# A change to a kernel

A Trainium2 kernel in raw Bass. Each change is traced through the code before it is run; then its result is given, and at the end why.

## The inputs

From the reference program:

~~~python
D_MODEL = 1024
BATCH = 1
SEQ = 256
DEPTH = 2
CTX_LEN = 256
GRID_W = 64
N_MOD = 6
CONV_DIM = 512
CONV_K = 31
MLA_HEADS = 8
Q_LORA = 384
KV_LORA = 256
QK_NOPE = 64
QK_ROPE = 32
V_HEAD = 64
QK_HEAD = QK_NOPE + QK_ROPE
AXIS_PAIRS = QK_ROPE // 4
ROPE_THETA = 10000.0
SOFTMAX_SCALE = 1.0 / math.sqrt(QK_HEAD)
Q_BLOCK = 128
GMLP_DIM = 512
GMLP_GROUPS = 8
GMLP_GROUP_DIM = GMLP_DIM // GMLP_GROUPS
CHUNK = 128
N_BRANCH = 3
COL_Q = 2 * CONV_DIM
COL_KV = COL_Q + Q_LORA
COL_KR = COL_KV + KV_LORA
COL_GM = COL_KR + QK_ROPE
COL_GATE = COL_GM + 2 * GMLP_DIM
IN_DIM = COL_GATE + N_BRANCH * D_MODEL
D_FF = 2816
N_EXPERTS = 8
TOP_K = 2
D_FF_EXPERT = 3584
MOE_BLOCK = 128
N_DENSE_LAYERS = (DEPTH + 1) // 2
N_MOE_LAYERS = DEPTH // 2
RMS_EPS = 1e-6
LN_EPS = 1e-5
kernel_name = "hybrid_conv_mla_gmlp_moe_dit"
~~~

The reference program's inputs, by name, type and shape:

~~~text
x: float32 [1, 256, 1024]
c: float32 [1, 1024]
ctx: float32 [1, 256, 1024]
c_ctx: float32 [1024]
w_mod: float32 [2, 1024, 6144]
b_mod: float32 [2, 6144]
norm_g: float32 [2, 4, 1024]
w_in: float32 [2, 1024, 5792]
b_gate: float32 [2, 3072]
conv_dw: float32 [2, 31, 512]
conv_db: float32 [2, 512]
conv_ln_g: float32 [2, 512]
conv_ln_b: float32 [2, 512]
w_conv_out: float32 [2, 512, 1024]
q_norm_g: float32 [2, 384]
w_uq: float32 [2, 384, 768]
kv_norm_g: float32 [2, 256]
w_ukv: float32 [2, 256, 1024]
w_attn_out: float32 [2, 512, 1024]
gmlp_ln_g: float32 [2, 512]
gmlp_ln_b: float32 [2, 512]
w_spatial: float32 [2, 8, 128, 128]
b_spatial: float32 [2, 8, 128]
w_gmlp_out: float32 [2, 512, 1024]
w_out: float32 [2, 1024, 1024]
ffn_w13: float32 [1, 1024, 5632]
ffn_w2: float32 [1, 2816, 1024]
router_w: float32 [1, 1024, 8]
moe_w13: float32 [1, 8, 1024, 7168]
moe_w2: float32 [1, 8, 3584, 1024]
~~~

## The kernel

This version passes the check below. Parts that the changes do not touch are left out, as marked.

~~~python
from contextlib import ExitStack
import numpy as np
import concourse.bass as bass
from concourse import mybir
F32 = mybir.dt.float32
F32R = mybir.dt.float32r
I32 = mybir.dt.int32
U32 = mybir.dt.uint32
ACT = mybir.ActivationFunctionType
ALU = mybir.AluOpType
AX = mybir.AxisListType
P = 128
D = 1024
KD = D // P
LAT = 256
TOK = 512
LAYERS = 2
HEADS = 8
QK_HEAD = 96
NOPE = 64
VH = 64
CONV = 512
TAPS = 31
PAD = TAPS // 2
GATES = 3
FF = 2816
FF_TILES = FF // P
FF_GROUPS = (8, 8, 6)
EXPERTS = 8
FFE = 3584
SLOTS = 128
CH = 1024
RAW = 4
SPLIT = 3
TAPS_CA = (5, 5, 5, 5)
TAPS_UNIT = (2, 3)
TAPS_GV = 5
SCALE = QK_HEAD ** -0.5
RMS_EPS = 1e-6
LN_EPS = 1e-5
PARAMS = (("b_mod", 48), ("norm_g", 32), ("b_gate", 24), ("conv_dw", 4 * TAPS), ("conv_db", 4),
          ("conv_ln_g", 4), ("conv_ln_b", 4), ("q_norm_g", 3), ("kv_norm_g", 2), ("gmlp_ln_g", 4),
          ("gmlp_ln_b", 4))
PCOL = {}
NPAR = 0
# ... lines 46 to 48 left out
NB = 7
HN = FFE // NB
KQ = HN // P
STEPS = []
for _q in range(1, NB + 1):
    STEPS += [("a", _q, 0), ("turn", _q - 1, 0)]
    if _q == 1:
        STEPS.append(("scatter", 0, 0))
    STEPS.append(("g", _q, 0))
    if _q == 1:
        STEPS.append(("scatter", 0, 1))
    STEPS += [("w2", _q - 1, 0), ("w2", _q - 1, 1)]
STEPS.insert(STEPS.index(("a", NB - 1, 0)), ("gather", 0, 0))
def parts_of(kind):
    return {"a": 2, "g": 2, "w2": 1}.get(kind, 0)
ECHUNKS = [(*_s, _p) for _s in STEPS for _p in range(parts_of(_s[0]))]
EPRE = 4
EFIRST = ECHUNKS.index(("a", NB, 0, 0))
ECH = KD // 2 * HN
EN = 6 * NB
ERAW = 6
ESPLIT = 6
BLOCKS_MIN, BLOCKS_MAX = 4, 11
BLOCKS = BLOCKS_MAX + 1
RC = 468
VECS = 6
MOD_START = 2 * KD
MOD_A = 3
MOD_B = 8
MODS = [(L, g, k) for L in range(LAYERS) for g in range(VECS) for k in range(KD)]
MOD_COL = 256
# ... lines 80 to 126 left out
CHUNK, ACC, PART = plan()
XLO_0 = 8 + 5 + 4 + 4 + 8 + 8 + FF_TILES
SQ_ALL = 2 * (KD + 5 + 4 + 4 + KD + KD) + KD
def stored(c):
    return (c - EFIRST) % EN
class Counts:
    def __init__(self):
        self.n = {}
    def next(self, s, k=1):
        self.n[s] = self.n.get(s, 0) + k
        return self.n[s]
def build(nc, A, out):
    with ExitStack() as ctx:
        at = [16512]
        def place(name, shape, dt, where=None):
            size = 4 * int(np.prod(shape[1:]))
            if where is None:
                where = at[0]
                at[0] += (size + 31) // 32 * 32
            return nc.alloc_sbuf_tensor_at(name, shape, dt, offset=where)
        def sem(name):
            return ctx.enter_context(nc.semaphore(name))
# ... lines 149 to 197 left out
        UPW = 4 * 2 * (LAT + 2 * PAD) * 4
# ... lines 199 to 206 left out
        V = place("V", [P, 4, HEADS * VH], F32, w1 + 16384)
# ... lines 208 to 228 left out
        ah_at = base + 4 * CH * (RAW + 2 * SPLIT)
        assert ring_a[4] + 4 * ECH <= ah_at and u0 == ah_at + 4 * 4 * ECH
        eraw = [place(f"eraw{i}", [P, ECH], F32, w) for i, w in
                enumerate([ah_at + 4 * ECH * i for i in range(4)] + ring_c[7:9])]
# ... lines 233 to 240 left out
        at[0] = ring_a[4] + 4 * ECH + 4 * HN
        rw = place("rw", [P, KD, EXPERTS], F32)
        rrp = place("rrp", [P, 2, BLOCKS], F32)
        wtp = place("wtp", [P, 2, BLOCKS + 1], F32)
        ids_f = place("ids_f", [P, BLOCKS], F32)
        ids_i = place("ids_i", [P, BLOCKS], I32)
        niter_i = place("niter_i", [P, 1], I32)
        assert at[0] <= ah_at, (at[0], ah_at)
        U = rc[:, 0:128]
        tri = rc[:, 128:400].rearrange("p (b c) -> p b c", b=17)
        eid16, thr16, roff16 = rc[:, 400:416], rc[:, 416:432], rc[:, 432:448]
        blk, idx8 = rc[:, 448:448 + BLOCKS], rc[:, 460:468]
        at[0] = ring_c[8] + 4 * ECH
# ... lines 254 to 274 left out
        before = place("before", [P, 17], F32)
# ... lines 276 to 283 left out
        S = place("S", [P, 2, SLOTS], F32, wsT_at)
# ... lines 285 to 288 left out
        def ftok(t, k, nk=1):
            return hres[:, k:k + nk, LAT + t * P:LAT + (t + 1) * P]
        ps = [ctx.enter_context(nc.psum_tensor(f"bank{i}", [P, 512], F32)) for i in range(8)]
        acc_bank = ps[0:2]
        STAT, MISC = ps[2], ps[3]
        sc_bank = ps[4:6]
        TB = ps[6]
# ... lines 296 to 348 left out
        e_lo = sem("e_lo")
        e_used = sem("e_used")
# ... lines 351 to 359 left out
        niter_ready = sem("niter_ready")
# ... lines 361 to 371 left out
        y_hi = sem("y_hi")
        y_lo = sem("y_lo")
        sct_psum = sem("sct_psum")
# ... lines 375 to 378 left out
        def p_(L, name, i=0, n=1):
            c = PCOL[name] + i
            return par[L][:, c:c + n]
        def streams(n):
            return [(0, LAT, 0)] + ([(LAT, TOK, 1)] if n == TOK else [])
        def live(L):
            return TOK if L < LAYERS - 1 else LAT
        def mod_bank(v):
            return (STAT if 2 <= v < VECS else sc_bank[v % 2])[:, 0:256]
        def column_bank(v):
            return STAT if 2 <= v < VECS else MISC
        UNITS = {L: [(j, h, t) for j in range(4) for h in range(2) for t in range(live(L) // P)]
                 for L in range(LAYERS)}
        def pair_units(L):
            return len(UNITS[L]) // 4
        def query_pair(L, s):
            j, r = divmod(s + 3, pair_units(L))
            if s == 0:
                return 0
            return j if r == 0 and 1 <= j < 4 else None
        def output_pair(L, s):
            j, r = divmod(s - 3, pair_units(L))
            return j - 1 if r == 0 and 1 <= j <= 4 else None
        def qT_of(j):
            return qT2 if j % 2 else qT
        def keys_of(t):
            return (0, TOK) if t < 2 else (LAT, TOK)
        def taken(eng, key):
            a = ACC[key]
            eng.wait_ge(acc_free[a % 2], a // 2 + 1)
# ... lines 409 to 411 left out
        def _(sp):
# ... lines 413 to 416 left out
            for i in range(MOD_START):
                sp.dma_start(mod_s[i][:], A["mod"][i]).then_inc(mods_landed[i], 16)
                if i == KD:
                    for L in range(LAYERS):
                        sp.dma_start(par[L][:], A["par"][L]).then_inc(par_landed, 16)
            def fetch(expert, c, place_):
                sp.dma_start(eraw[place_ % ERAW][:], expert[:, c].rearrange("a p n -> (a p) n")
                             ).then_inc(raw_e[place_ % ERAW], 16)
            def fetch_first(i):
                fetch(A["moe"][0:1], stored(i + (EFIRST if i < EPRE else -EPRE)), i)
            total = len(CHUNK)
            for c in range(total):
# ... lines 429 to 438 left out
                for L in range(LAYERS):
                    if c == CHUNK[("gv", L, 2)]:
                        sp.wait_ge(sc_ready, sum(len(UNITS[i]) for i in range(L + 1)))
                        sp.dma_start(wsT[:], A["wsT"][L]).then_inc(layer_landed, 16)
                        sp.dma_start(bsp[:], A["bsp"][L]).then_inc(layer_landed, 16)
# ... lines 444 to 447 left out
            sp.wait_ge(ft_in, KD)
            for i in range(4, EPRE + ERAW):
                if i >= ERAW:
                    sp.wait_ge(e_lo, i - ERAW + 1)
                fetch_first(i)
            sp.wait_ge(niter_ready, 1)
            n_iter = sp.value_load(niter_i[0:1, 0:1], min_val=BLOCKS_MIN, max_val=BLOCKS_MAX)
            with sp.Fori(0, n_iter) as it:
                this = sp.value_load(ids_i[0:1, bass.ds(it, 1)], min_val=0, max_val=EXPERTS - 1)
                following = sp.value_load(ids_i[0:1, bass.ds(it + 1, 1)], min_val=0, max_val=EXPERTS - 1)
                for c in range(EN):
                    sp.wait_ge(e_lo, it * EN + (EPRE + c + 1))
                    m = c + ERAW
                    of_next = m >= EN or ECHUNKS[m][1] == NB and ECHUNKS[m][0] != "w2"
                    fetch(A["moe"][bass.ds(following if of_next else this, 1)], stored(m), EPRE + m)
            sp.wait_ge(e_lo, n_iter * EN + (EPRE + ERAW))
            for half in range(2):
                sp.wait_ge(fin_ready, KD // 2 * (half + 1))
                ks = slice(KD // 2 * half, KD // 2 * (half + 1))
                sp.dma_start(out[:, ks, :], hres[:, ks, 0:LAT]).then_inc(out_landed, 16)
            sp.wait_ge(out_landed, 32)
        @block.gpsimd
        def _(pool):
# ... lines 471 to 474 left out
            for i in range(VECS * KD):
# ... lines 476 to 479 left out
                pool.dma_start(mod_b[i % MOD_B][:], A["mod"][VECS * KD + i]).then_inc(modb_landed[i % MOD_B], 16)
            pool.wait_ge(chunk_used, len(CHUNK))
            pool.memset(macc[:], 0.0)
            pool.memset(yh[:].bitcast(F32), 0.0)
            pool.memset(yl[:].bitcast(F32), 0.0).then_inc(y_lo, 1)
        @block.tensor
        def _(pe):
            n = Counts()
            def mm3(dst, wh, wl, xh, xl, first, last):
                pe.matmul(dst, wh, xh, start=first, stop=False, skip_group_check=True)
                pe.matmul(dst, wh, xl, start=False, stop=False, skip_group_check=True)
                return pe.matmul(dst, wl, xh, start=False, stop=last, skip_group_check=True)
            def weights(key):
                c = CHUNK[key]
                pe.wait_ge(w_lo, c + 1)
                return whi[c % SPLIT], wlo[c % SPLIT]
            def bank(key):
                a = ACC[key]
                if a >= 2:
                    pe.wait_ge(acc_free[a % 2], a // 2)
                return acc_bank[a % 2]
            def column_tile(key, xh, xl, nk, ntok, off=0, acc=None, wait_x=None, signal=chunk_used):
                wh, wl = weights(key)
                b = bank(acc or key)
                for k in range(nk):
                    if wait_x is not None:
                        pe.wait_ge(x_lo, wait_x[k])
                    cols = slice(off + k * P, off + (k + 1) * P)
                    mm = mm3(b[:, 0:ntok], wh[:, cols], wl[:, cols], xh[:, k, 0:ntok], xl[:, k, 0:ntok],
                             k == 0, k == nk - 1)
                mm.then_inc(signal, 1)
            def stat_bank():
                if n.n.get(sumsq_psum):
                    pe.wait_ge(std_ready, n.n[sumsq_psum])
            def sum_squares(nk, src, ntok):
                stat_bank()
                for k in range(nk):
                    pe.wait_ge(sq_ready, n.next(sq_ready))
                    mm = pe.matmul(STAT[:, 0:ntok], ones[:], src(k), start=(k == 0), stop=(k == nk - 1))
                mm.then_inc(sumsq_psum, 1)
                n.next(sumsq_psum)
# ... lines 521 to 541 left out
            def turn_rows(v):
                pe.wait_ge(mod_rows, v + 1)
                for h in range(2):
                    c0 = MOD_COL + 16 * (v % VECS) + 8 * h
                    mm = pe.matmul(column_bank(v)[:, c0:c0 + 8], modrow[v % 2][:, h * P:(h + 1) * P], sel8[:],
                                   start=True, stop=True, skip_group_check=True)
                mm.then_inc(modcol_done, 1)
# ... lines 549 to 608 left out
                def queries(j):
                    wh, wl = weights(("uq", L, j))
                    for hh_ in range(2):
                        b = bank(("uq", L, j, hh_))
                        for k in range(3):
                            cols = slice((k * 2 + hh_) * P, (k * 2 + hh_ + 1) * P)
                            mm = mm3(b[:, 0:nq], wh[:, cols], wl[:, cols], cnh[:, 2 + k, 0:nq],
                                     cnl[:, 2 + k, 0:nq], k == 0, k == 2)
                        mm.then_inc(chunk_used if hh_ else part, 1)
                def scores(u):
                    j, h, t = units[u]
                    if (h, t) == (0, 0):
                        taken(pe, ("uv", L, 3))
                        taken(pe, ("uq", L, j, 0))
                        taken(pe, ("uq", L, j, 1))
                    if base_u + u >= 2:
                        pe.wait_ge(exp_ready, base_u + u - 1)
                    lo, hi = keys_of(t)
                    pe.matmul(sc_bank[u % 2][:, 0:hi - lo], qT_of(j)[:, h, t * P:(t + 1) * P],
                              kT[:, 2 * j + h, lo:hi], start=True, stop=True).then_inc(sc_ready, 1)
                def turn(u):
                    lo, hi = keys_of(units[u][2])
                    pe.wait_ge(exp_ready, base_u + u + 1)
                    if base_u + u:
                        pe.wait_ge(pt_ready, base_u + u)
                    for i in range((hi - lo) // P):
                        mm = pe.transpose(TB[:, i * P:(i + 1) * P], pr[:, u % 2, i * P:(i + 1) * P], ident[:])
                    mm.then_inc(pt_psum, 1)
                def values(u):
                    j, h, t = units[u]
                    lo, hi = keys_of(t)
                    nk = (hi - lo) // P
                    pe.wait_ge(pt_ready, base_u + u + 1)
                    if base_u + u >= 2:
                        pe.wait_ge(o_ready, base_u + u - 1)
                    for i in range(nk):
                        mm = pe.matmul(o_bank[u % 2][:, 0:VH], pT[:, u % 2, i * P:(i + 1) * P],
                                       V[:, lo // P + i, (2 * j + h) * VH:(2 * j + h + 1) * VH],
                                       start=(i == 0), stop=(i == nk - 1))
                    mm.then_inc(o_psum, 1)
                def outputs(j):
                    pe.wait_ge(o_ready, base_u + (j + 1) * pair_units(L))
                    b = bank(("ot", L, j))
                    for t in range(nq // P):
                        mm = pe.transpose(b[:, t * P:(t + 1) * P], otok[:, t, :], ident[:])
                    mm.then_inc(ot_psum, 1)
# ... lines 655 to 808 left out
            pe.wait_ge(ft_ready, 4)
            def gather():
                for half in range(2):
                    for i in range(4):
                        k = 4 * half + i
                        for t in range(2):
                            mm = pe.matmul(ps[6 + half][:, i * P:(i + 1) * P], ftok(t, k)[:, 0, :],
                                           S[:, t, :], start=(t == 0), stop=(t == 1), skip_group_check=True)
                    mm.then_inc(g_psum, 1)
            def product13(which, it, c, count):
                if count is not None:
                    pe.wait_ge((silu_done, h_done)[which], count)
                for k in range(KD):
                    if k % 4 == 0:
                        pe.wait_ge(e_lo, it * EN + (c + k // 4 + 1))
                    wh, wl = ehi[(c + k // 4) % ESPLIT], elo[(c + k // 4) % ESPLIT]
                    cols = slice(k % 4 * HN, (k % 4 + 1) * HN)
                    mm = mm3(acc_bank[which][:, 0:HN], xgh[:, k, :], xgl[:, k, :], wh[:, cols], wl[:, cols],
                             k == 0, k == KD - 1)
                    if k % 4 == 3:
                        mm.then_inc(e_used, 1)
            def turn_slots():
                for t in range(2):
                    mm = pe.transpose(MISC[:, t * P:(t + 1) * P], S[:, t, :], ident[:])
                mm.then_inc(st_psum, 1)
            pe.wait_ge(s_ready, 1)
            gather()
            turn_slots()
            pe.wait_ge(xg_lo, 2)
            product13(0, 0, 0, None)
            product13(1, 0, 2, None)
            pe.wait_ge(niter_ready, 1)
            n_iter = pe.value_load(niter_i[0:1, 0:1], min_val=BLOCKS_MIN, max_val=BLOCKS_MAX)
            def scatter(it, last):
                pe.wait_ge(y_lo, it * 2 + 1)
                for m in (3,) if last else range(3):
                    half, t = m // 2, m % 2
                    b = ps[5 + m % 3]
                    if last:
                        pe.wait_ge(sct_done, it * 4 + 1)
                    cols = slice(half * 512, half * 512 + 512)
                    pe.matmul(b[:], STr[:, t, :], yh[:, cols], start=True, stop=False, skip_group_check=True)
                    pe.matmul(b[:], STr[:, t, :], yl[:, cols], start=False, stop=True,
                              skip_group_check=True).then_inc(sct_psum, 1)
            with pe.Fori(0, n_iter) as it:
                c = EPRE
                for kind, q, half in STEPS:
                    if kind == "scatter":
                        scatter(it, half)
                        if half:
                            turn_slots()
                    elif kind == "gather":
                        pe.wait_ge(s_ready, it + 2)
                        pe.wait_ge(sct_done, it * 4 + 4)
                        gather()
                    elif kind == "turn":
                        pe.wait_ge(h_done, it * NB + (q + 1))
                        for i in range(KQ):
                            mm = pe.transpose(ps[4][:, i * P:(i + 1) * P], hq[:, i * P:(i + 1) * P], ident[:])
                        mm.then_inc(hT_psum, 1)
                    elif kind == "w2":
                        if half == 0:
                            pe.wait_ge(hT_lo, it * NB + (q + 1))
                        elif q == 0:
                            pe.wait_ge(st_ready, it + 2)
                        pe.wait_ge(e_lo, it * EN + (c + 1))
                        wh, wl = ehi[c % ESPLIT], elo[c % ESPLIT]
                        for k in range(KQ):
                            cols = slice(k * 512, (k + 1) * 512)
                            mm = mm3((STAT, MISC)[half][:], hTh[:, k, :], hTl[:, k, :], wh[:, cols], wl[:, cols],
                                     q == 0 and k == 0, q == NB - 1 and k == KQ - 1)
                        mm.then_inc(e_used, 1)
                    else:
                        if (kind, q) == ("a", NB):
                            pe.wait_ge(xg_lo, it * 2 + 4)
                        product13(("a", "g").index(kind), it, c, it * NB + q)
                    c += parts_of(kind)
            scatter(n_iter, 0)
            scatter(n_iter, 1)
            pe.wait_ge(rdiag_ready, 1)
            for pair in range(4):
                for i in range(2):
                    k = 2 * pair + i
                    for t in range(2):
# ... lines 893 to 897 left out
        def _(act):
            n = Counts()
            hi_done = [0]
            def round_to(c_last):
                while hi_done[0] <= min(c_last, len(CHUNK) - 1):
                    c = hi_done[0]
                    act.wait_ge(raw_landed[c % RAW], 16 * (c // RAW + 1))
                    if c >= SPLIT:
                        act.wait_ge(chunk_used, c - SPLIT + 1)
                    nc.scalar.copy(whi[c % SPLIT][:], raw[c % RAW][:]).then_inc(w_hi, 1)
                    hi_done[0] += 1
            def chain(ins):
                ins.then_inc(act_chain, 1)
                act.wait_ge(act_chain, n.next(act_chain))
            def await_acc(key, chunk=None):
                round_to(CHUNK[chunk or key] + 2)
                act.wait_ge(chunk_used, CHUNK[chunk or key] + 1)
                return acc_bank[ACC[key] % 2], acc_free[ACC[key] % 2]
            def await_part(key, chunk):
                round_to(CHUNK[chunk] + 1)
                act.wait_ge(part, PART[key] + 1)
                return acc_bank[ACC[key] % 2], acc_free[ACC[key] % 2]
            def root(ntok, inv_n, which):
                act.wait_ge(sumsq_psum, n.next(sumsq_psum))
                nc.scalar.activation(std[:, 0:ntok], STAT[:, 0:ntok], ACT.Sqrt, bias=eps[:, which:which + 1],
                                     scale=inv_n).then_inc(std_ready, 1)
            def affine_hi(which, ntok, dst, chunks_at=()):
                for k in range(KD):
                    if k in chunks_at:
                        round_to(hi_done[0])
                    for lo, hi, s in streams(ntok):
                        act.wait_ge(norm_t, n.next(norm_t))
                        nc.scalar.activation(dst[:, k, lo:hi], t16[:, k, lo:hi], ACT.Identity,
                                             bias=modT[:, s, 24 * which + k:24 * which + k + 1]).then_inc(x_hi, 1)
            def pre_squares():
                for k in range(KD):
                    nc.scalar.activation(t16[:, k, :], hres[:, k, :], ACT.Square).then_inc(sq_ready, 1)
            def round_e(it, c):
                act.wait_ge(raw_e[c % ERAW], (it * (EN // ERAW) + (c // ERAW + 1)) * 16)
                if not (isinstance(it, int) and c < ESPLIT):
                    act.wait_ge(e_used, it * EN + (c - ESPLIT + 1))
                nc.scalar.copy(ehi[c % ESPLIT][:], eraw[c % ERAW][:]).then_inc(e_hi, 1)
            def copy_rows(v):
                act.wait_ge(mod_used, KD * (v + 1))
                if v >= 2:
                    act.wait_ge(modcol_done, v - 1)
                nc.scalar.copy(modrow[v % 2][:], mod_bank(v)).then_inc(mod_rows, 1)
# ... lines 945 to 965 left out
                def low_rank(t, name, ntok):
                    b, free = await_acc((name, L))
                    nc.scalar.copy(c32[:, t, 0:ntok], b[:, 0:ntok]).then_inc(free, 1)
                    act.wait_ge(free, ACC[(name, L)] // 2 + 1)
                    nc.scalar.activation(sq5[:, t, 0:ntok], c32[:, t, 0:ntok], ACT.Square).then_inc(sq_ready, 1)
# ... lines 971 to 976 left out
                def low_norm(tiles, ntok, g_name):
                    for t in tiles:
                        act.wait_ge(norm_t, n.next(norm_t))
                        nc.scalar.copy(cnh[:, t, 0:ntok], sq5[:, t, 0:ntok]).then_inc(x_hi, 1)
# ... lines 981 to 1009 left out
                def take_queries(j):
                    for hh_ in range(2):
                        key = ("uq", L, j, hh_)
                        b, free = (await_acc if hh_ else await_part)(key, ("uq", L, j))
                        if nq == TOK:
                            nc.scalar.copy(qT_of(j)[64:96, hh_, LAT:TOK], b[64:96, LAT:TOK])
                        nc.scalar.copy(qT_of(j)[0:64, hh_, 0:nq], b[0:64, 0:nq]).then_inc(sig_ready, 1)
# ... lines 1017 to 1151 left out
            def copy_gathered(k):
                for half in range(2):
                    act.wait_ge(g_psum, k + (half + 1))
                    nc.scalar.copy(xgh[:, 4 * half:4 * half + 4, :],
                                   ps[6 + half][:].rearrange("p (k s) -> p k s", k=4)).then_inc(xg_hi, 1)
            def copy_slots(k):
                act.wait_ge(st_psum, k)
                nc.scalar.copy(STr[:], MISC[:, 0:2 * P].rearrange("p (t s) -> p t s", t=2)).then_inc(st_ready, 1)
            def silu(it, c, count):
                act.wait_ge(e_used, it * EN + (c + 2))
                if count is not None:
                    act.wait_ge(h_done, count)
                nc.scalar.activation(sact[:], acc_bank[0][:, 0:HN], ACT.Silu).then_inc(silu_done, 1)
            act.wait_ge(e_exp, 1)
            nc.scalar.activation(ew[:, 2:4], ew[:, 0:2], ACT.Exp).then_inc(e_exp, 1)
            for c in range(2, 4):
                round_e(0, c)
            copy_gathered(0)
            copy_slots(1)
            for c in range(4, ESPLIT + 1):
                round_e(0, c)
            silu(0, 0, None)
            for c in range(ESPLIT + 1, ESPLIT + EPRE):
                round_e(0, c)
            act.wait_ge(niter_ready, 1)
            n_iter = act.value_load(niter_i[0:1, 0:1], min_val=BLOCKS_MIN, max_val=BLOCKS_MAX)
            with act.Fori(0, n_iter) as it:
                c = EPRE
                for kind, q, half in STEPS:
                    if (kind, half) == ("scatter", 1):
                        copy_slots(it + 2)
                    elif kind == "turn":
                        act.wait_ge(hT_psum, it * NB + (q + 1))
                        nc.scalar.copy(hTh[:], ps[4][:].rearrange("p (k s) -> p k s", k=KQ)).then_inc(hT_hi, 1)
                    elif kind == "w2":
                        round_e(it, c + ESPLIT)
                        if q == NB - 1:
                            act.wait_ge(sct_psum, it * 4 + 4)
                            nc.scalar.copy(yh[:, half * 512:half * 512 + 512], (STAT, MISC)[half][:]
                                           ).then_inc(y_hi, 1)
                    elif kind in ("a", "g"):
                        round_e(it, c + ESPLIT)
                        if kind == "a":
                            silu(it, c, it * NB + q)
                        if (kind, q) == ("g", NB - 1):
                            act.wait_ge(e_used, it * EN + (c + 2))
                            copy_gathered(it * 2 + 2)
                        round_e(it, c + ESPLIT + 1)
                    c += parts_of(kind)
            for t in range(2):
                act.wait_ge(sct_done, n_iter * 4 + 4)
                nc.scalar.activation(msq[:], macc[:, t, :], ACT.Square, accum_out=fin_sq[:, t:t + 1]
                                     ).then_inc(sq_ready, 1)
                act.wait_ge(sq_ready, SQ_ALL + t + 1)
            nc.scalar.activation(std[:, 0:2], fin_sq[:], ACT.Sqrt, bias=eps[:, 0:1], scale=1.0 / D
                                 ).then_inc(std_ready, 1)
        @block.vector
        def _(dve):
# ... lines 1210 to 1212 left out
            def rest_to(c_last):
                while lo_done[0] <= min(c_last, len(CHUNK) - 1):
                    c = lo_done[0]
                    dve.wait_ge(w_hi, c + 1)
                    dve.tensor_tensor(wlo[c % SPLIT][:], raw[c % RAW][:], whi[c % SPLIT][:].bitcast(F32),
                                      ALU.subtract).then_inc(w_lo, 1)
                    lo_done[0] += 1
            def chain(ins):
                ins.then_inc(dve_chain, 1)
                dve.wait_ge(dve_chain, n.next(dve_chain))
            def await_acc(key, chunk=None):
                rest_to(CHUNK[chunk or key] + 2)
                dve.wait_ge(chunk_used, CHUNK[chunk or key] + 1)
                return acc_bank[ACC[key] % 2], acc_free[ACC[key] % 2]
            def await_part(key, chunk):
                rest_to(CHUNK[chunk] + 1)
                dve.wait_ge(part, PART[key] + 1)
                return acc_bank[ACC[key] % 2], acc_free[ACC[key] % 2]
            def invert(ntok):
                dve.wait_ge(std_ready, n.next(std_ready))
                chain(dve.reciprocal(rstd[:, 0:ntok], std[:, 0:ntok]))
            def lo_of(dst, x, hi_part):
                dve.wait_ge(x_hi, n.next(x_hi))
                dve.tensor_tensor(dst, x, hi_part.bitcast(F32), ALU.subtract).then_inc(x_lo, 1)
            def modulated(which, ntok, dst_h, dst_l, chunks_at=()):
                sts = streams(ntok)
# ... lines 1239 to 1255 left out
            def residual(which, ntok, y):
                for k in range(KD):
                    chain(dve.tensor_tensor(y[:, k, 0:ntok], y[:, k, 0:ntok], rstd[:, 0:ntok], ALU.mult))
                    sts = streams(ntok)
                    for i, (lo, hi, s) in enumerate(sts):
                        ins = dve.scalar_tensor_tensor(hres[:, k, lo:hi], y[:, k, lo:hi],
                                                       modc[:, 2 * which + 1, s, k:k + 1], hres[:, k, lo:hi],
                                                       ALU.mult, ALU.add)
                        if i == len(sts) - 1:
                            ins.then_inc(res_ready, 1)
# ... lines 1266 to 1303 left out
            for L in range(LAYERS):
# ... lines 1305 to 1327 left out
                def low_norm(tiles, ntok, name):
                    invert(ntok)
                    for i, t in enumerate(tiles):
                        dve.scalar_tensor_tensor(sq5[:, t, 0:ntok], c32[:, t, 0:ntok], p_(L, name, i),
                                                 rstd[:, 0:ntok], ALU.mult, ALU.mult).then_inc(norm_t, 1)
                    dve.wait_ge(norm_t, n.next(norm_t, len(tiles)))
                    for i, t in enumerate(tiles):
                        lo_of(cnl[:, t, 0:ntok], sq5[:, t, 0:ntok], cnh[:, t, 0:ntok])
# ... lines 1336 to 1355 left out
                def turn_queries(j):
                    for hh_ in range(2):
                        key = ("uq", L, j, hh_)
                        b, free = (await_acc if hh_ else await_part)(key, ("uq", L, j))
                        dve.wait_ge(sig_ready, n.next(sig_ready))
                        chain(dve.tensor_tensor(rstd[64:96, 0:LAT], b[96:128, 0:LAT], rope[96:128, :], ALU.mult))
                        chain(dve.tensor_tensor(rstd[64:96, LAT:TOK], b[64:96, 0:LAT], rope[64:96, :], ALU.mult))
                        dve.tensor_tensor(qT_of(j)[64:96, hh_, 0:LAT], rstd[64:96, 0:LAT], rstd[64:96, LAT:TOK],
                                          ALU.add).then_inc(free, 1)
                        taken(dve, key)
                for s in range(len(units) + 4):
# ... lines 1367 to 1383 left out
                    if out_j is not None:
                        dve.wait_ge(x_hi, n.next(x_hi))
                        a = ACC[("ot", L, out_j)]
                        dve.tensor_tensor(ol[:, out_j, 0:nq], acc_bank[a % 2][:, 0:nq],
                                          oh[:, out_j, 0:nq].bitcast(F32), ALU.subtract).then_inc(acc_free[a % 2], 1)
                    if s and query_pair(L, s) is not None:
                        turn_queries(query_pair(L, s))
# ... lines 1391 to 1395 left out
                def centre(x):
                    chain(dve.tensor_scalar(rstd[:, 0:nq], STAT[:, 0:nq], 1.0 / CONV, None, ALU.mult))
                    for i in range(4):
                        dve.tensor_tensor(x[:, i, 0:nq], x[:, i, 0:nq], rstd[:, 0:nq], ALU.subtract).then_inc(sub_ready, 1)
                    dve.wait_ge(sub_ready, n.next(sub_ready, 4))
                rest_to(CHUNK[("gu", L, 0)] + 2)
# ... lines 1402 to 1482 left out
            dve.wait_ge(const_landed, 16 * (n_const + 3))
            def rest_e(it, c):
                dve.wait_ge(e_hi, it * EN + (c + 1))
                dve.tensor_tensor(elo[c % ESPLIT][:], eraw[c % ERAW][:], ehi[c % ESPLIT][:].bitcast(F32),
                                  ALU.subtract).then_inc(e_lo, 1)
            def rest_gathered(k):
                for half in range(2):
                    dve.wait_ge(xg_hi, k + (half + 1))
                    dve.tensor_tensor(xgl[:, 4 * half:4 * half + 4, :],
                                      ps[6 + half][:].rearrange("p (k s) -> p k s", k=4),
                                      xgh[:, 4 * half:4 * half + 4, :].bitcast(F32), ALU.subtract).then_inc(xg_lo, 1)
            def hidden(it, c, q):
                dve.wait_ge(e_used, it * EN + (c + 2))
                dve.wait_ge(silu_done, it * NB + (q + 1))
                dve.tensor_tensor(hq[:], acc_bank[1][:], sact[:], ALU.mult).then_inc(h_done, 1)
            def slots_of(x, col):
                dve.tensor_scalar(S[:, 0, :], iota[:], x[:, 0, col], None, ALU.is_equal)
                dve.tensor_scalar(S[:, 1, :], iota[:], x[:, 1, col], None, ALU.is_equal).then_inc(s_ready, 1)
            def per_token(x):
                return x.rearrange("p (o c) -> p o c", o=1).broadcast_to([P, 2, 8])
# ... lines 1503 to 1513 left out
            dve.tensor_tensor(ew[:, 0:2].rearrange("p (t o) -> p t o", o=1), top[:, :, 1:2], top[:, :, 0:1],
                              ALU.subtract).then_inc(e_exp, 1)
            dve.wait_ge(rank_psum, 1)
            chain(dve.scalar_tensor_tensor(rr[:], STAT[:, 0:16].rearrange("p (t e) -> p t e", t=2), 1.0, mask[:],
                                           ALU.add, ALU.mult))
            slots_of(rr, slice(0, 1))
            rest_e(0, 1)
            rest_gathered(0)
            rest_e(0, 2)
            def per_block(x):
                return x.rearrange("p (o c) -> p o c", o=1).broadcast_to([P, BLOCKS, 16])
            chain(dve.tensor_tensor(valid[:], STAT[:, 16:24].rearrange("p (o e) -> p o e", o=1).broadcast_to([P, 2, 8]),
                                    thr16.rearrange("p (r e) -> p r e", r=2), ALU.is_gt))
            chain(dve.tensor_tensor(prod17[:], tri, valid[:].rearrange("p (o r) e -> p o (r e)", o=1).broadcast_to(
                [P, 17, 16]), ALU.mult))
            chain(dve.tensor_reduce(before[:], prod17[:], AX.X, ALU.add))
            chain(dve.scalar_tensor_tensor(bsel[:], valid[:].rearrange("p r e -> p (r e)"), -100.0, before[:, 0:16],
                                           ALU.mult, ALU.add))
            chain(dve.tensor_tensor(choose[:], per_block(bsel[:]),
                                    blk.rearrange("p (b o) -> p b o", o=1).broadcast_to([P, BLOCKS, 16]),
                                    ALU.is_equal))
            chain(dve.tensor_tensor(prod[:, 0], choose[:], per_block(eid16), ALU.mult))
            chain(dve.tensor_reduce(ids_f[:], prod[:, 0], AX.X, ALU.add))
            chain(dve.tensor_copy(ids_i[:], ids_f[:]))
            dve.tensor_copy(niter_i[:], before[:, 16:17]).then_inc(niter_ready, 1)
            dve.wait_ge(niter_ready, 1)
            def of_blocks(dst, src16):
                chain(dve.tensor_tensor(
                    prod[:], choose[:].rearrange("p (o b) c -> p o b c", o=1).broadcast_to([P, 2, BLOCKS, 16]),
                    src16.rearrange("p t (o r) e -> p t o (r e)", o=1).broadcast_to([P, 2, BLOCKS, 16]), ALU.mult))
                chain(dve.tensor_reduce(dst, prod[:], AX.X, ALU.add))
            chain(dve.tensor_tensor(rr16[:], rr[:].rearrange("p t (o e) -> p t o e", o=1).broadcast_to([P, 2, 2, 8]),
                                    roff16.rearrange("p (o r e) -> p o r e", o=1, r=2).broadcast_to([P, 2, 2, 8]),
                                    ALU.subtract))
            of_blocks(rrp[:], rr16[:])
            rest_e(0, 3)
            rest_e(0, 4)
            rest_e(0, 5)
            n_iter = dve.value_load(niter_i[0:1, 0:1], min_val=BLOCKS_MIN, max_val=BLOCKS_MAX)
            dve.wait_ge(e_exp, 2)
            chain(dve.tensor_scalar(ew[:, 4:6], ew[:, 2:4], 1.0, None, ALU.add))
            chain(dve.reciprocal(ew[:, 6:8], ew[:, 4:6]))
            chain(dve.tensor_tensor(ew[:, 4:6], ew[:, 2:4], ew[:, 6:8], ALU.mult))
            def of_tokens(x):
                return x.rearrange("p (t o) -> p t o", o=1).broadcast_to([P, 2, 8])
            chain(dve.tensor_tensor(oh1[:], oh1[:], of_tokens(ew[:, 6:8]), ALU.mult))
# ... lines 1560 to 1563 left out
            of_blocks(wtp[:, :, 1:], wt16[:])
            for c in range(ESPLIT, ESPLIT + EPRE - 1):
                rest_e(0, c)
            hidden(0, 2, 0)
            rest_e(0, ESPLIT + EPRE - 1)
            def add_rows(it, last):
                for m in (3,) if last else range(3):
                    t, cols = m % 2, slice(m // 2 * 512, m // 2 * 512 + 512)
                    dve.wait_ge(sct_psum, it * 4 + (m + 1))
                    dve.scalar_tensor_tensor(macc[:, t, cols], ps[5 + m % 3][:], wtp[:, t, bass.ds(it, 1)],
                                             macc[:, t, cols], ALU.mult, ALU.add).then_inc(sct_done, 1)
            with dve.Fori(0, n_iter) as it:
                c = EPRE
                for kind, q, half in STEPS:
                    if kind == "scatter":
                        add_rows(it, half)
                        if half:
                            dve.wait_ge(st_ready, it + 2)
                            slots_of(rrp, bass.ds(it + 1, 1))
                    elif kind == "turn":
                        dve.wait_ge(hT_hi, it * NB + (q + 1))
                        dve.tensor_tensor(hTl[:], ps[4][:].rearrange("p (k s) -> p k s", s=P),
                                          hTh[:].bitcast(F32), ALU.subtract).then_inc(hT_lo, 1)
                    elif kind == "w2":
                        rest_e(it, c + ESPLIT)
                        if q == NB - 1:
                            dve.wait_ge(y_hi, it * 2 + (half + 1))
                            cols = slice(half * 512, half * 512 + 512)
                            dve.tensor_tensor(yl[:, cols], (STAT, MISC)[half][:], yh[:, cols].bitcast(F32),
                                              ALU.subtract).then_inc(y_lo, 1)
                    elif kind in ("a", "g"):
                        rest_e(it, c + ESPLIT)
                        if kind == "g":
                            hidden(it, c, q)
                        if (kind, q) == ("g", NB - 1):
                            rest_gathered(it * 2 + 2)
                        rest_e(it, c + ESPLIT + 1)
                    c += parts_of(kind)
            add_rows(n_iter, 0)
            add_rows(n_iter, 1)
            dve.wait_ge(std_ready, n.next(std_ready))
            chain(dve.reciprocal(rcol[:], std[:, 0:2]))
            for t in range(2):
                ins = dve.tensor_scalar(rdiag[:, t, :], ident[:], rcol[:, t:t + 1], None, ALU.mult)
            ins.then_inc(rdiag_ready, 1)
# ... lines 1609 to 1613 left out
COL_Q = 2 * CONV
COL_KV = COL_Q + 384
COL_KR = COL_KV + 256
COL_GM = COL_KR + 32
COL_GATE = COL_GM + 1024
SWAP = [8 * (i // 8 ^ 1) + i % 8 for i in range(32)]
def tiles(w):
    k, n = w.shape[0] // P, w.shape[1]
    w = w.reshape(k, P, n).transpose(1, 0, 2).reshape(P, k * n)
    if k * n < CH:
        w = np.concatenate([w, w[:, :CH - k * n]], axis=1)
    return w
def dense_chunk(a, key):
    kind, L = key[0], key[1]
    w_in = a["w_in"]
    col = {"kv0": COL_KV, "kv1": COL_KV + P, "q0": COL_Q, "q1": COL_Q + P, "q2": COL_Q + 2 * P}
    if kind in col:
# ... lines 1631 to 1634 left out
    if kind in ("ca", "cg", "gu", "gv"):
        c = {"ca": 0, "cg": CONV, "gu": COL_GM, "gv": COL_GM + CONV}[kind] + key[2] * P
        return tiles(w_in[L, :, c:c + P])
    if kind in ("uk", "uv"):
# ... lines 1639 to 1653 left out
    if kind in ("fa", "fg"):
# ... lines 1655 to 1658 left out
def expert_chunks(a):
    w13 = a["moe_w13"][0].reshape(EXPERTS, 2, KD // 2, P, 2, NB, HN)
    w2 = a["moe_w2"][0].reshape(EXPERTS, NB, KQ, P, 2, 512)
    out = np.empty((EXPERTS, EN, P, ECH), np.float32)
    for c, (kind, q, half, p) in enumerate(ECHUNKS):
        w = w2[:, q, :, :, half] if kind == "w2" else w13[:, p, :, :, "ag".index(kind), q % NB]
        out[:, stored(c)] = w.transpose(0, 2, 1, 3).reshape(EXPERTS, P, ECH)
    return out
def rotations():
    inv = np.float32(10000.0) ** (-np.arange(8, dtype=np.float32) / np.float32(8))
    t = np.arange(LAT)
    row, col = (t // 64).astype(np.float32), (t % 64).astype(np.float32)
    ang = np.concatenate([inv[:, None] * row] * 2 + [inv[:, None] * col] * 2, axis=0)
    sign = np.where(np.arange(32) // 8 % 2 == 0, -1.0, 1.0)[:, None]
    out = np.zeros((P, LAT), np.float32)
    out[64:96] = np.cos(ang)
    out[96:128] = np.sin(ang) * sign
    return out
def kernel(**inputs):
# ... lines 1678 to 1681 left out
    arrays = {
# ... lines 1683 to 1689 left out
        "rc": np.concatenate([np.triu(np.ones((P, P), np.float32), 1)] + [np.tile(x.astype(np.float32), (P, 1)) for x in (
            np.concatenate([np.tril(np.ones((16, 16)), -1).reshape(-1), np.ones(16)]), np.tile(np.arange(8), 2),
            np.concatenate([[-1], np.zeros(7), np.full(8, SLOTS)]), np.repeat([0, SLOTS], 8),
            np.arange(BLOCKS) - 100, np.arange(8))], axis=1),
        "iota": np.tile(np.arange(1, SLOTS + 1, dtype=np.float32), (P, 1)),
# ... lines 1695 to 1706 left out
    A = {k: nc.dram_tensor(f"in_{k}", v.shape, F32, kind="ExternalInput").ap() for k, v in arrays.items()}
    out = nc.dram_tensor("out_h", (P, KD, LAT), F32, kind="ExternalOutput").ap()
# ... lines 1709 to 1712 left out
~~~

## The check

Each version is built for the chip and then run in the instruction-level simulator with its race detector on. The run must end, and the outputs must be finite and agree with the reference within bounds. A version can fail by a data race, a semaphore race, a deadlock, NaN or inf, wrong values, a read of memory that it has not written, or a refusal by the build. The simulator fills memory that was never written with NaN and refuses most reads of bytes that still belong to an earlier tile.

## Change 1, to the kernel above

~~~diff
--- before.py
+++ after.py
@@ -62,10 +62,13 @@
 def parts_of(kind):
     return {"a": 2, "g": 2, "w2": 1}.get(kind, 0)
 ECHUNKS = [(*_s, _p) for _s in STEPS for _p in range(parts_of(_s[0]))]
+LAST_STEPS = [_s for _s in STEPS if _s[0] != "gather" and not (_s[0] in ("a", "g") and _s[1] == NB)]
+LAST_CHUNKS = [(*_s, _p) for _s in LAST_STEPS for _p in range(parts_of(_s[0]))]
 EPRE = 4
 EFIRST = ECHUNKS.index(("a", NB, 0, 0))
 ECH = KD // 2 * HN
 EN = 6 * NB
+EN_LAST = len(LAST_CHUNKS)
 ERAW = 6
 ESPLIT = 6
 BLOCKS_MIN, BLOCKS_MAX = 4, 11
@@ -244,7 +247,7 @@
         wtp = place("wtp", [P, 2, BLOCKS + 1], F32)
         ids_f = place("ids_f", [P, BLOCKS], F32)
         ids_i = place("ids_i", [P, BLOCKS], I32)
-        niter_i = place("niter_i", [P, 1], I32)
+        niter_i = place("niter_i", [P, 2], I32)
         assert at[0] <= ah_at, (at[0], ah_at)
         U = rc[:, 0:128]
         tri = rc[:, 128:400].rearrange("p (b c) -> p b c", b=17)
@@ -451,8 +454,8 @@
                     sp.wait_ge(e_lo, i - ERAW + 1)
                 fetch_first(i)
             sp.wait_ge(niter_ready, 1)
-            n_iter = sp.value_load(niter_i[0:1, 0:1], min_val=BLOCKS_MIN, max_val=BLOCKS_MAX)
-            with sp.Fori(0, n_iter) as it:
+            n_last = sp.value_load(niter_i[0:1, 1:2], min_val=BLOCKS_MIN - 1, max_val=BLOCKS_MAX - 1)
+            with sp.Fori(0, n_last) as it:
                 this = sp.value_load(ids_i[0:1, bass.ds(it, 1)], min_val=0, max_val=EXPERTS - 1)
                 following = sp.value_load(ids_i[0:1, bass.ds(it + 1, 1)], min_val=0, max_val=EXPERTS - 1)
                 for c in range(EN):
@@ -460,7 +463,11 @@
                     m = c + ERAW
                     of_next = m >= EN or ECHUNKS[m][1] == NB and ECHUNKS[m][0] != "w2"
                     fetch(A["moe"][bass.ds(following if of_next else this, 1)], stored(m), EPRE + m)
-            sp.wait_ge(e_lo, n_iter * EN + (EPRE + ERAW))
+            this = sp.value_load(ids_i[0:1, bass.ds(n_last, 1)], min_val=0, max_val=EXPERTS - 1)
+            for m in range(ERAW, EN_LAST):
+                sp.wait_ge(e_lo, n_last * EN + (EPRE + m - ERAW + 1))
+                fetch(A["moe"][bass.ds(this, 1)], stored(ECHUNKS.index(LAST_CHUNKS[m])), EPRE + m)
+            sp.wait_ge(e_lo, n_last * EN + (EPRE + EN_LAST))
             for half in range(2):
                 sp.wait_ge(fin_ready, KD // 2 * (half + 1))
                 ks = slice(KD // 2 * half, KD // 2 * (half + 1))
@@ -839,6 +846,7 @@
             product13(1, 0, 2, None)
             pe.wait_ge(niter_ready, 1)
             n_iter = pe.value_load(niter_i[0:1, 0:1], min_val=BLOCKS_MIN, max_val=BLOCKS_MAX)
+            n_last = pe.value_load(niter_i[0:1, 1:2], min_val=BLOCKS_MIN - 1, max_val=BLOCKS_MAX - 1)
             def scatter(it, last):
                 pe.wait_ge(y_lo, it * 2 + 1)
                 for m in (3,) if last else range(3):
@@ -850,9 +858,9 @@
                     pe.matmul(b[:], STr[:, t, :], yh[:, cols], start=True, stop=False, skip_group_check=True)
                     pe.matmul(b[:], STr[:, t, :], yl[:, cols], start=False, stop=True,
                               skip_group_check=True).then_inc(sct_psum, 1)
-            with pe.Fori(0, n_iter) as it:
+            def iteration(it, steps):
                 c = EPRE
-                for kind, q, half in STEPS:
+                for kind, q, half in steps:
                     if kind == "scatter":
                         scatter(it, half)
                         if half:
@@ -883,6 +891,9 @@
                             pe.wait_ge(xg_lo, it * 2 + 4)
                         product13(("a", "g").index(kind), it, c, it * NB + q)
                     c += parts_of(kind)
+            with pe.Fori(0, n_last) as it:
+                iteration(it, STEPS)
+            iteration(n_last, LAST_STEPS)
             scatter(n_iter, 0)
             scatter(n_iter, 1)
             pe.wait_ge(rdiag_ready, 1)
@@ -1175,29 +1186,36 @@
                 round_e(0, c)
             act.wait_ge(niter_ready, 1)
             n_iter = act.value_load(niter_i[0:1, 0:1], min_val=BLOCKS_MIN, max_val=BLOCKS_MAX)
-            with act.Fori(0, n_iter) as it:
+            n_last = act.value_load(niter_i[0:1, 1:2], min_val=BLOCKS_MIN - 1, max_val=BLOCKS_MAX - 1)
+            def round_next(it, c, steps):
+                if steps is STEPS or c < EPRE + EN_LAST:
+                    round_e(it, c)
+            def iteration(it, steps):
                 c = EPRE
-                for kind, q, half in STEPS:
+                for kind, q, half in steps:
                     if (kind, half) == ("scatter", 1):
                         copy_slots(it + 2)
                     elif kind == "turn":
                         act.wait_ge(hT_psum, it * NB + (q + 1))
                         nc.scalar.copy(hTh[:], ps[4][:].rearrange("p (k s) -> p k s", k=KQ)).then_inc(hT_hi, 1)
                     elif kind == "w2":
-                        round_e(it, c + ESPLIT)
+                        round_next(it, c + ESPLIT, steps)
                         if q == NB - 1:
                             act.wait_ge(sct_psum, it * 4 + 4)
                             nc.scalar.copy(yh[:, half * 512:half * 512 + 512], (STAT, MISC)[half][:]
                                            ).then_inc(y_hi, 1)
                     elif kind in ("a", "g"):
-                        round_e(it, c + ESPLIT)
+                        round_next(it, c + ESPLIT, steps)
                         if kind == "a":
                             silu(it, c, it * NB + q)
-                        if (kind, q) == ("g", NB - 1):
+                        if (kind, q) == ("g", NB - 1) and steps is STEPS:
                             act.wait_ge(e_used, it * EN + (c + 2))
                             copy_gathered(it * 2 + 2)
-                        round_e(it, c + ESPLIT + 1)
+                        round_next(it, c + ESPLIT + 1, steps)
                     c += parts_of(kind)
+            with act.Fori(0, n_last) as it:
+                iteration(it, STEPS)
+            iteration(n_last, LAST_STEPS)
             for t in range(2):
                 act.wait_ge(sct_done, n_iter * 4 + 4)
                 nc.scalar.activation(msq[:], macc[:, t, :], ACT.Square, accum_out=fin_sq[:, t:t + 1]
@@ -1535,7 +1553,8 @@
             chain(dve.tensor_tensor(prod[:, 0], choose[:], per_block(eid16), ALU.mult))
             chain(dve.tensor_reduce(ids_f[:], prod[:, 0], AX.X, ALU.add))
             chain(dve.tensor_copy(ids_i[:], ids_f[:]))
-            dve.tensor_copy(niter_i[:], before[:, 16:17]).then_inc(niter_ready, 1)
+            chain(dve.tensor_copy(niter_i[:, 0:1], before[:, 16:17]))
+            dve.tensor_scalar(niter_i[:, 1:2], before[:, 16:17], 1.0, None, ALU.subtract).then_inc(niter_ready, 1)
             dve.wait_ge(niter_ready, 1)
             def of_blocks(dst, src16):
                 chain(dve.tensor_tensor(
@@ -1550,6 +1569,7 @@
             rest_e(0, 4)
             rest_e(0, 5)
             n_iter = dve.value_load(niter_i[0:1, 0:1], min_val=BLOCKS_MIN, max_val=BLOCKS_MAX)
+            n_last = dve.value_load(niter_i[0:1, 1:2], min_val=BLOCKS_MIN - 1, max_val=BLOCKS_MAX - 1)
             dve.wait_ge(e_exp, 2)
             chain(dve.tensor_scalar(ew[:, 4:6], ew[:, 2:4], 1.0, None, ALU.add))
             chain(dve.reciprocal(ew[:, 6:8], ew[:, 4:6]))
@@ -1572,12 +1592,15 @@
                     dve.wait_ge(sct_psum, it * 4 + (m + 1))
                     dve.scalar_tensor_tensor(macc[:, t, cols], ps[5 + m % 3][:], wtp[:, t, bass.ds(it, 1)],
                                              macc[:, t, cols], ALU.mult, ALU.add).then_inc(sct_done, 1)
-            with dve.Fori(0, n_iter) as it:
+            def rest_next(it, c, steps):
+                if steps is STEPS or c < EPRE + EN_LAST:
+                    rest_e(it, c)
+            def iteration(it, steps):
                 c = EPRE
-                for kind, q, half in STEPS:
+                for kind, q, half in steps:
                     if kind == "scatter":
                         add_rows(it, half)
-                        if half:
+                        if half and steps is STEPS:
                             dve.wait_ge(st_ready, it + 2)
                             slots_of(rrp, bass.ds(it + 1, 1))
                     elif kind == "turn":
@@ -1585,20 +1608,23 @@
                         dve.tensor_tensor(hTl[:], ps[4][:].rearrange("p (k s) -> p k s", s=P),
                                           hTh[:].bitcast(F32), ALU.subtract).then_inc(hT_lo, 1)
                     elif kind == "w2":
-                        rest_e(it, c + ESPLIT)
+                        rest_next(it, c + ESPLIT, steps)
                         if q == NB - 1:
                             dve.wait_ge(y_hi, it * 2 + (half + 1))
                             cols = slice(half * 512, half * 512 + 512)
                             dve.tensor_tensor(yl[:, cols], (STAT, MISC)[half][:], yh[:, cols].bitcast(F32),
                                               ALU.subtract).then_inc(y_lo, 1)
                     elif kind in ("a", "g"):
-                        rest_e(it, c + ESPLIT)
+                        rest_next(it, c + ESPLIT, steps)
                         if kind == "g":
                             hidden(it, c, q)
-                        if (kind, q) == ("g", NB - 1):
+                        if (kind, q) == ("g", NB - 1) and steps is STEPS:
                             rest_gathered(it * 2 + 2)
-                        rest_e(it, c + ESPLIT + 1)
+                        rest_next(it, c + ESPLIT + 1, steps)
                     c += parts_of(kind)
+            with dve.Fori(0, n_last) as it:
+                iteration(it, STEPS)
+            iteration(n_last, LAST_STEPS)
             add_rows(n_iter, 0)
             add_rows(n_iter, 1)
             dve.wait_ge(std_ready, n.next(std_ready))
~~~

### Trace

**Step 1. The hunks.**
- Tables: `LAST_STEPS` drops the gather and both ("a", 7) and ("g", 7); `LAST_CHUNKS`, `EN_LAST`.
- `niter_i` grows from [P, 1] to [P, 2].
- SP: loop trips become `n_last`; an unrolled tail fetches m = 6..37 into `eraw`, with `raw_e`; a new final `e_lo` wait.
- PE: the body becomes `iteration(it, steps)`, looped `n_last` times, then run once with `LAST_STEPS`; touches `e_used`, `hT_psum`, banks STAT, MISC, 4 and 5 to 7.
- ACT: the same split; `round_next` gates `round_e`; `copy_gathered` is gated.
- DVE: `niter_i[:, 1:2]` is written; `rest_next` gates `rest_e`; `slots_of` and `rest_gathered` are gated.

**Step 2. Chunk numbering.** Each q of 1..7 has 2+2+1+1 = 6 chunks, so `EN` = 42. ("a", 7) sits at 36, 37, ("g", 7) at 38, 39, and w2 of q = 6 at 40, 41. `EN_LAST` is 38. `LAST_CHUNKS[36]` and `[37]` are the two w2 halves, and `ECHUNKS.index` maps them back to 40 and 41, so `stored` picks the right weights. Entries 0..35 are unchanged. On the PE's numbering, c starts at 4, so the last pair has c = 40 and 41.

**Step 3. SP fetches.** Does the tail reuse an `eraw` slot too early? For m = 6 the place is 10, slot 4, and the wait is `e_lo` at n_last*42+5, which covers place 4, the slot's previous user. For m = 37, place 41, the wait is for 36 chunks, covering place 35. The loop's final trip has already fetched the next block's chunks 0..5 with `following`. The tail's `this` reads `ids_i` at `n_last`, at most 10 of 12 columns. Slots line up across trips because 42 is a multiple of 6. No fault here.

**Step 4. Total of `e_lo`.** The prologue rounds 10 chunks and each full trip 42. In the tail, `round_next` passes c+6 < 42 (and c+7 for the second part), so chunks 10..41, that is 32. The sum is n_last*42+42, equal to SP's final wait and to the PE's last need, c+1 = 42. No hang on this semaphore.

**Step 5. `niter_i`.** It grows by 4 bytes inside 32-byte rounding. The first column is written under `chain`; the second is `tensor_scalar` with an immediate 1.0 from `before`, whose `tensor_reduce` was chained, then `niter_ready`. All loads of column 1 follow a wait on `niter_ready`. The range 3..10 matches the stated bounds. Both operands are in SBUF, and the int32 output conversion is the same as the copy's.

**Step 6. Skipped gather.** Which waits go with it? The PE loses `s_ready` at it+2 and `sct_done` at it*4+4; the latter stood before bank 5 to 7 reuse. The final `scatter(n_iter, 0)` writes bank 5, read by `add_rows(n_last, 1)`. It waits `y_lo` at n_iter*2+1, raised by the DVE's second `yl` subtraction, which is after that `add_rows` in the DVE's strict FIFO queue, so the read precedes it. `S` is not rebuilt, but the tail's `turn_slots` still transposes the S of block n_last, and `copy_slots(it + 2)` supplies `STr` and the `st_ready` that w2 half 1 of q = 0 awaits. That one is covered.

**Step 7. Turn of q = 6 in the tail.** It waits `h_done` at n_last*7+7. The prologue gives 1 and q = 1..6 give six more in the trip, so the value is reached without ("g", 7). Then `hT_psum`, `hT_hi` and `hT_lo` follow in order. `hTh` is overwritten only after `hT_psum`, whose transposes come after the q = 5 w2 matmuls on the PE, and the Trainium skill's TensorE page says matmuls complete in program order. That ordering survives.

**Step 8. What makes ACT wait for w2 of q = 6?** The ACT lines are:

`round_next(it, c + ESPLIT, steps)`
`act.wait_ge(sct_psum, it * 4 + 4)`
`nc.scalar.copy(yh[:, half * 512:half * 512 + 512], (STAT, MISC)[half][:]`

There is no direct wait on the w2 product. In the full form, `round_e(it, c + ESPLIT)` contains `act.wait_ge(e_used, it * EN + (c - ESPLIT + 1))` with its own c being the caller's c+6, which resolves to `e_used` ≥ it*42 + caller's c + 1. The PE increments `e_used` for exactly that chunk after its w2 matmuls. So the rounding of a later chunk also served as the completion wait before `yh` is copied.

In the full trip, half 0 of q = 6 has c = 44 (4 + 40), so the wait was it*42+45, the w2 matmul's own increment. In the tail the c is 40, and `round_next` sees 46 < 42, false, so it emits nothing. For half 1, 47 < 42 is false as well.

**Step 9. Can another wait order it in the tail?** ACT's preceding instruction is the `turn` copy of `hTh`, after `hT_psum` at n_last*7+7. At that moment the PE has issued the transposes and stands at `pe.wait_ge(hT_lo, it * NB + (q + 1))`, which needs the DVE after `hT_hi`. `sct_psum` at n_last*4+4 was met by the tail's scatters near q = 1. So ACT goes straight from the `hTh` copy to reading STAT. The PE then writes STAT with the q = 6 products: 4 k-tiles of 3 matmuls. Nothing orders the two, and the read comes naturally before or during the writes.

**Step 10. The DVE side.** `rest_next` is skipped too; `yl` waits only for `y_hi`, which the early ACT copy raises. It also reads STAT, then MISC, with no wait on the PE. In the full form its order came through ACT's `e_used` wait. `y_lo` is then raised early, though the PE meets `scatter(n_iter, 0)` after its own w2 in program order, so that wait neither hangs nor mends the read.

**Step 11. Is an earlier skipped rounding harmful as well?** For c = 36 (l = 32, ("g", 6)), the skipped `round_next` is followed on the DVE by `hidden`, which has its own `e_used` wait at c+2. For w2 of q = 5 (c = 38, 39) nothing reads STAT afterwards. `silu` has its own wait. Only the q = 6 copies lose their guard.

**Step 12. Weighing.** Space, chunk counts, fetch slots and semaphore totals agree, so neither a hang nor a refusal is expected. The unguarded `yh` copy stands on every schedule: ScalarE and VectorE read STAT and MISC while TensorE writes the same bank and quadrants. The PSUM page calls that a collision, and values missing the last q = 6 products would follow. With the race detector on, the forecast is a data race reported first, on STAT, ahead of any comparison of values.

Verdict before the run: it fails with a data race (chance of passing: 4 in 100).

### Result

The version failed with a data race.

~~~text
PsumBankConflict: PSUM bank conflict (core 0): PE WRITE(bank2) and the earlier Activation READ(bank2) both use PSUM bank 2, partitions 0-31, and nothing orders them: the earlier instruction is Activation instruction #1351 and engine PE is only synchronized with Activation instructions through #1350.
Prior Instruction I-12783 : ACT TensorCopy wait:S[sct_psum]>=R[Activation_tmp_12780] out=[dt.float32r@yh_198_set:[[1024, 128], [1, 512]]] in=[dt.float32@bank2_set:[[512, 128], [1, 512]]]  update:S[y_hi]++1
Current Instruction I-10099 :  PE Matmult wait:S[e_lo]>=R[PE_tmp_10096] out=[dt.float32@bank2_set:[[512, 128], [1, 512]]] in=[dt.float32r@ehi4_158_set:[[2048, 128], [1, 512]], dt.float32r@hTh_197_set:[[512, 128], [1, 128]]] start_tensor_calc=False stop_tensor_calc=False tile_size=(128, 128) tile_position=(0, 0) 
~~~

## Trying a fix

Step 8 found this. Bank2 is STAT: Activation I-12783, waiting only on `sct_psum`, copies it into `yh`; PE I-10099 writes it after `e_lo`. The `round_next` gate dropped the only `e_used` wait. The copy needs its own, which `y_hi` extends to the DVE.

~~~diff
--- before.py
+++ after.py
@@ -1202,4 +1202,5 @@
                         round_next(it, c + ESPLIT, steps)
                         if q == NB - 1:
+                            act.wait_ge(e_used, it * EN + (c + 1))
                             act.wait_ge(sct_psum, it * 4 + 4)
                             nc.scalar.copy(yh[:, half * 512:half * 512 + 512], (STAT, MISC)[half][:]
~~~

In the tail, c = 40 and 41 give `e_used` n_last*42+41 and +42, the increments of the two w2 products themselves. The PE reaches them with `hT_lo`, which depends on nothing after the new wait, so no deadlock appears. In full trips the wait repeats one that `round_e` made. Banks 5 to 7, slots and totals stay ordered. The remaining risk is a fault hidden in the omitted final phase. Chance of passing: 90 in 100.

The patched version passed the check.

The run confirms that both halves now pass the race detector and agree with the reference; the patched version was not run on a chip. The patch cures the fault: ACT waits for the last matmul of each half, and the DVE's `yl` reads follow through `y_hi`. It gives up no part of the change. In the loop the line adds no order. For the final phase, whose lines are left out, only the passing run speaks.

## Why change 1 failed

An ACT or DVE read of a TensorE product in PSUM must be ordered after the completion of that product, by its own wait or through another engine's. The message reports the lack of any order between the ACT read and the PE write of the same bank and partitions. Before the change, the rounding of a later chunk supplied that wait. The PSUM page says such accesses collide when they overlap in time and colliding readers mostly get wrong data. Without an overlap the early copy still misses the last product.

The trace in hindsight. The forecast was right. Step 8 decided it, by resolving the skipped `round_e` to the product's own `e_used` count, and step 9 ruled out the other waits. Step 11 is too broad where it says that nothing reads STAT after the `w2` of q = 5: the q = 6 copies read it later, and what holds is that the q = 5 step itself has no such read. Step 12 takes it for certain that the reads overlap the writes in time; the message shows only that nothing orders them, and step 9 rightly left both "before or during" open. Step 5 leaned on the int32 conversion acting as the copy's does, which no printed line proves; the patched version keeps that line and passed, so the simulator accepts it. The doubts closed in steps 3, 4, 6 and 7 rest on lines that the patched version keeps too. The DVE's read named in step 10 is mended there through `y_hi`.

To carry over. When a change skips a call, as this peeled last iteration skips rounding work, resolve each wait inside the skipped call to the instruction that meets it, and check whether a later access, such as a PSUM read, relied on that wait.
